# A change to a kernel

A Trainium2 kernel in raw Bass. Each change is traced through the code before it is run; then its result is given, and at the end why.

## The inputs

From the reference program:

~~~python
D_MODEL = 1024
BATCH = 1
SEQ = 512
DEPTH = 1
DEC_BATCH = 8
DEC_SEQ = 8
PAST_LEN = 4096
PAGE_SIZE = 128
N_META = 16
MLA_HEADS = 8
MLA_NOPE = 64
MLA_ROPE = 32
MLA_V = 64
MLA_KV_LORA = 256
MLA_Q_LORA = 768
MLA_SCALE = (MLA_NOPE + MLA_ROPE) ** -0.5
DSA_HEADS = 8
DSA_HEAD_DIM = 64
DSA_SCALE = DSA_HEAD_DIM ** -0.5
IDX_HEADS = 8
IDX_DIM = 64
TOPK_MAX = 256
D_FF = 2816
CONV_W = 3
ROPE_THETA = 10000.0
EPS = 1e-6
Q_BLOCK = 128
NEG_INF = -1e30
MIX_SIZES = (MLA_Q_LORA, MLA_KV_LORA, MLA_ROPE,
             DSA_HEADS * DSA_HEAD_DIM, DSA_HEADS * DSA_HEAD_DIM, DSA_HEADS * DSA_HEAD_DIM,
             IDX_HEADS * IDX_DIM, IDX_DIM, IDX_HEADS, D_MODEL, D_MODEL)
D_IN = (MLA_Q_LORA + MLA_KV_LORA + MLA_ROPE + 3 * DSA_HEADS * DSA_HEAD_DIM
        + IDX_HEADS * IDX_DIM + IDX_DIM + IDX_HEADS + 2 * D_MODEL)
kernel_name = 'mla_dsa_gated_hybrid_step'
~~~

The reference program's inputs, by name, type and shape:

~~~text
x_prompt: float32 [1, 512, 1024]
x_sample: float32 [8, 8, 1024]
cache_mla_ckv: float32 [1, 320, 128, 256]
cache_mla_kpe: float32 [1, 320, 128, 32]
cache_dsa_k: float32 [1, 320, 128, 8, 64]
cache_dsa_v: float32 [1, 320, 128, 8, 64]
cache_idx_k: float32 [1, 320, 128, 64]
state_ffn_conv: float32 [1, 8, 2, 2816]
page_table: int32 [8, 32]
meta_tokens: float32 [16, 1024]
norm1_g: float32 [1, 1024]
w_in: float32 [1, 1024, 5224]
g_q: float32 [1, 768]
g_kv: float32 [1, 256]
w_uq: float32 [1, 768, 8, 96]
w_uk: float32 [1, 256, 8, 64]
w_uv: float32 [1, 256, 8, 64]
w_br_a: float32 [1, 512, 1024]
w_br_b: float32 [1, 512, 1024]
w_o: float32 [1, 1024, 1024]
norm2_g: float32 [1, 1024]
w_ffn_g: float32 [1, 1024, 2816]
w_ffn_u: float32 [1, 1024, 2816]
ffn_conv_w: float32 [1, 3, 2816]
ffn_conv_b: float32 [1, 2816]
w_ffn_d: float32 [1, 2816, 1024]
final_g: float32 [1024]
~~~

## The kernel

This version passes the check below. Parts that the changes do not touch are left out, as marked.

~~~python
from contextlib import ExitStack
import numpy as np
import concourse.bass as bass
import concourse.mybir as mybir
F32 = mybir.dt.float32
I32 = mybir.dt.int32
U32 = mybir.dt.uint32
ACT = mybir.ActivationFunctionType
ALU = mybir.AluOpType
AX = mybir.AxisListType
D = 1024
KD = D // 128
NP = 528
# ... lines 14 to 16 left out
NS = NB * NT
H = 8
# ... lines 19 to 25 left out
NEG = -1e30
# ... lines 27 to 29 left out
DSA_SCALE = 64.0 ** -0.5
TOPK_P = 132
TOPK_S = 256
NTILE = 5
TW = [128, 128, 128, 128, 80]
NCOL = 592
LAST = 576
UP_A = 376
UP_B = NCOL - UP_A
C_CQ, C_CKV, C_KPE, C_QB, C_KB, C_VB, C_QI, C_KI, C_WI, C_GA, C_GB = (
# ... lines 40 to 61 left out
    def sem(self, signal):
        name = SHARED.get(signal, signal)
        if name not in self.sems:
            self.sems[name] = self.ctx.enter_context(self.nc.semaphore(name))
        return self.sems[name]
    def tick(self, signal, *key, by=1):
        name = SHARED.get(signal, signal)
        self.count[name] = self.count.get(name, 0) + by
        assert (signal, *key) not in self.now or not key, (signal, key)
        self.now[(signal, *key)] = self.count[name]
        self.last.sem, self.last.value = self.sem(signal), self.count[name]
        return by
    def upto(self, signal, *key):
        return 1 if self.values is None else self.values[(signal, *key)]
# ... lines 76 to 82 left out
        self.mem, self.at, self.end = mem, start, end
    def take(self, *shape, dtype=F32):
        n = int(np.prod(shape))
        assert self.at + n <= self.end, ("SBUF", shape, self.at + n - self.end)
        v = self.mem[:, self.at:self.at + n]
        self.at += n
        if dtype is not F32:
            v = v.bitcast(dtype)
        if len(shape) == 2:
            v = v.rearrange("p (a b) -> p a b", a=shape[0])
        elif len(shape) == 3:
            v = v.rearrange("p (a b c) -> p a b c", a=shape[0], b=shape[1])
        elif len(shape) == 4:
            v = v.rearrange("p (a b c d) -> p a b c d", a=shape[0], b=shape[1], c=shape[2])
        return v
def token_cols(m):
    return slice(128 * m, 128 * m + TW[m])
def trunk(nc, I, O, scratch, events):
    ctx = ExitStack()
    with ctx:
        S = Signals(nc, ctx, events)
        sem, tick, upto, same, last = S.sem, S.tick, S.upto, S.same, S.last
        mem = ctx.enter_context(nc.sbuf_tensor("mem", [128, 53200], F32))
        PS = ctx.enter_context(nc.psum_tensor("PS", [128, 8, 512], F32))
        K = Region(mem, 0, 31000)
        ident = K.take(128)
# ... lines 109 to 127 left out
        qbT, kbT, vb = K.take(4, NCOL), K.take(4, NCOL), K.take(5, 512)
        ql_s, qpe_s, qi_s = K.take(2, 512), K.take(512), K.take(512)
# ... lines 130 to 151 left out
        T = Region(mem, 53200 - TOPK_S - 64, 53200)
        slot_bias = T.take(TOPK_S)
        new_bias = T.take(8, 8)
        picks_at = A.at
        HALF = PAST // 2
        ROW = HALF + NT
        pick_scores = mem[:, picks_at:picks_at + ROW]
# ... lines 159 to 171 stand in the diff
        rows_at = P.at
        rows = P.take(5, 1024)
        q_wide = P.take(2, 512)
        prod_at = P.at
        prod = P.take(1024)
        v_sums = prod[:, 512:1024]
        dots_k = P.take(16, 64)
# ... lines 179 to 185 stand in the diff
        head_max, head_sum = P.take(8), P.take(8)
        C = Region(mem, K.at, rows_at)
        C2 = Region(mem, heads_at, qb_at)
        C3 = Region(mem, sel_at, picks_at)
        vb_at = qb_at + 2 * 4 * NCOL
# ... lines 191 to 220 left out
        o_mixT = mem[:, heads_at + 8192:heads_at + 8192 + KD * NCOL].rearrange("p (a b) -> p a b", a=KD)
        F1.take(8192 + KD * NCOL - 6 * 2048)
        h2T = mem[:, F1.at:F1.at + KD * NCOL].rearrange("p (a b) -> p a b", a=KD)
        F1.take(5, D)
        x2 = F1.take(5, D)
        hT_at = F2.at
        F2.take(KD, NCOL)
        up_at = F2.at
# ... lines 229 to 235 stand in the diff
        x_norm = mem[:, hT_at:hT_at + 2048].rearrange("p (a b) -> p a b", a=2)
        conv_out = mem[:, K.at:K.at + FF]
        conv_w = mem[:, K.at + FF:K.at + FF + 88]
        conv_rows = mem[:, K.at + FF + 96:K.at + FF + 96 + 128]
        last_two = mem[:, K.at + FF + 256:K.at + FF + 256 + 36].rearrange("p (a b) -> p a b", a=2)
# ... lines 241 to 254 left out
        banks, before = {}, {}
# ... lines 256 to 323 left out
        def load_w(sp, name):
# ... lines 325 to 334 left out
            else:
                at = {"c0": 0, "c1": 512, "g0": C_GA, "g1": C_GB, "g2": C_GA + 512, "g3": C_GB + 512}.get(name)
                at = chunk_at[name][0] if at is None else at
                sp.dma_start(dst, w[:, :, at:at + 512]).then_inc(sem(f"w_{name}_in"), tick(f"w_{name}_in", name, by=16))
# ... lines 339 to 349 left out
        def act_unit(act, u):
# ... lines 351 to 371 left out
            elif kind == "kl":
                act.copy(kT[0:64, :, 512:528], PS[0:64, b[0], 0:128].rearrange("p (h n) -> p h n", h=H)).then_inc(
                    sem("unit_act"), tick("unit_act", *u))
            elif kind == "ql":
                act.copy(ql_s[:, m, :].rearrange("p (b h t) -> p h b t", b=NB, h=H),
                                PS[:, b[0], :].rearrange("p (h b t) -> p h b t", h=H, b=NB)).then_inc(
# ... lines 378 to 384 left out
            elif kind == "gt":
# ... lines 386 to 388 left out
                act.activation(gate_out[:, m % 2, UP_A:NCOL], PS[:, b[1], 0:UP_B], ACT.Sigmoid).then_inc(
                    sem("unit_act"), tick("unit_act", *u))
        def act_turn(act, key):
# ... lines 392 to 394 left out
            cols = token_cols(m)
# ... lines 396 to 426 left out
        def rope(dve, link, dst, src, cos, sin, half):
# ... lines 428 to 430 left out
            wide = lambda t: t.unsqueeze(1).to_broadcast([n, h, t.shape[1]])
# ... lines 432 to 436 left out
        def dve_unit(dve, link, u):
# ... lines 438 to 467 left out
            elif kind == "cq":
# ... lines 469 to 473 left out
                dve.tensor_scalar(small[r, 32 + 2 * m:33 + 2 * m], small[r, 32 + 2 * m:33 + 2 * m], 1.0 / KVL,
                                         EPS, ALU.mult, ALU.add).then_inc(
# ... lines 476 to 486 left out
            elif kind == "uq":
# ... lines 488 to 497 left out
                if m == 4:
                    dve.wait_ge(sem("q_roped"), upto("q_roped", m, 1))
                    dve.wait_ge(sem("turned"), upto("turned", "qi", 4, 2))
                    dve.tensor_copy(dup[0:NS].rearrange("p h (a n) -> p h a n", a=4),
                                           q[0:NS, :, 64:96].unsqueeze(2).to_broadcast([NS, H, 4, 32])).then_inc(
# ... lines 503 to 516 left out
        def pe_unit(pe, u):
# ... lines 518 to 526 left out
            cols = token_cols(m) if kind not in ("kn", "kl", "ql", "wt", "gt") else None
# ... lines 528 to 568 left out
            elif kind == "vm":
                pe.wait_ge(sem("wuv_in"), upto("wuv_in", 0))
                cols = token_cols(m) if m < 4 else slice(LAST, LAST + 16)
                n = 128 if m < 4 else 16
                ins = groups(0, wuv, 2, ckvT, 512)
            elif kind == "gt":
                name = f"g{m // 4}"
                pe.wait_ge(sem(f"w_{name}_in"), upto(f"w_{name}_in", name))
                at = 128 * (m % 4)
# ... lines 578 to 619 left out
        def pe_sturn(pe, key, srcs, width, right=None):
# ... lines 621 to 623 left out
            bank = PS[:, sturn_bank(key), :].rearrange("p (a n) -> p a n", n=width)
# ... lines 625 to 642 left out
        def pe_index_turn(pe, n):
# ... lines 644 to 647 left out
            for i in range(2):
# ... lines 649 to 652 left out
                for q in range(4):
                    at = 128 * (4 * (2 * g + i) + q)
                    ins = pe.transpose(PS[:, 2 + i, 128 * q:128 * q + 128], ik_raw[b % 5][:, at:at + 128], ident)
                ins.then_inc(sem("ik_turned"), tick("ik_turned", n, i))
        def pe_index(pe):
            def dots(n):
# ... lines 659 to 666 left out
                first, second = ikT[:, 2 * (no % 2), :], ikT[:, 2 * (no % 2) + 1, :]
# ... lines 668 to 672 left out
            def weigh(n):
# ... lines 674 to 721 left out
        def dve_index(dve, link):
# ... lines 723 to 739 left out
            dve.tensor_tensor(wb.rearrange("p (b n) -> p b n", b=NB)[:, :, 0:NT],
                              same_t.unsqueeze(1).to_broadcast([128, NB, NT]),
                              PS[:, 4, 0:NB].unsqueeze(2).to_broadcast([128, NB, NT]), ALU.mult).then_inc(
# ... lines 743 to 746 left out
            dve.tensor_tensor(pick_scores[HI, HALF:ROW], PS[HI, 7, 0:NT], causal8[HI], ALU.add).then_inc(
# ... lines 748 to 787 left out
        def sp_heads(sp):
            sp.wait_ge(sem("turned_act"), upto("turned_act", "uq", 4, 1))
            sp.dma_start(scratch["qi"], mem[:, lent_end:qb_at]).then_inc(sem("heads_stored"), tick("heads_stored", by=16))
            sp.dma_start(scratch["qT"], flat(qT)[0:96]).then_inc(sem("heads_stored"), tick("heads_stored", by=16))
            sp.wait_ge(sem("unit_act"), upto("unit_act", "kl", 0))
            sp.dma_start(scratch["kT"], flat(kT)[0:96]).then_inc(sem("heads_stored"), tick("heads_stored", by=16))
            sp.wait_ge(sem("unit_act"), upto("unit_act", "vm", 4))
            sp.dma_start(scratch["vm"][:, 0:2048], flat(vm)[:, 0:2048]).then_inc(
                sem("heads_stored"), tick("heads_stored", by=16))
            sp.dma_start(scratch["vm"][0:16, 2048:2560], flat(vm)[0:16, 2048:2560]).then_inc(
                sem("heads_stored"), tick("heads_stored", by=16))
        def sp_gates(sp):
# ... lines 800 to 802 left out
            for i, (j, ft) in enumerate(gate_tiles):
                sp.wait_ge(sem("unit_act"), upto("unit_act", "gt", i))
                sp.dma_start(scratch["gates"][:, j, ft, :], gate_out[:, i % 2, :]).then_inc(
# ... lines 806 to 827 left out
        def pe_latent(pe):
            phase_a_done(pe)
            def turn(b, k):
# ... lines 831 to 927 left out
        def act_latent(act):
            phase_a_done(act)
            def exp(b):
                row = row_scores[b % 2]
                act.wait_ge(sem("neg_max"), upto("neg_max", b))
                act.activation(row, row, ACT.Exp, bias=col[:, b % 2, 0:1], accum_out=col[:, b % 2, 1:2]).then_inc(
# ... lines 934 to 939 left out
            def dots(b):
# ... lines 941 to 965 left out
                if b == NB - 1:
                    act.dma_start(vb[:, 0:4, :], O["new_v_p"][0, 0, 0:512].rearrange("(m p) h d -> p m (h d)", p=128)
                                  ).then_inc(sem("vb_back"), tick("vb_back", by=16))
                    act.dma_start(flat(qT)[0:96], scratch["qT"]).then_inc(sem("heads_back"), tick("heads_back", by=16))
                    act.dma_start(flat(vm)[:, 0:2048], scratch["vm"][:, 0:2048]).then_inc(
                        sem("heads_back"), tick("heads_back", by=16))
                    act.dma_start(flat(vm)[0:16, 2048:2560], scratch["vm"][0:16, 2048:2560]).then_inc(
                        sem("heads_back"), tick("heads_back", by=16))
            def outputs(b):
# ... lines 975 to 981 left out
                act.activation(st[:, 5:7], st[:, 0:4:2], ACT.Exp, bias=st[:, 4:5], scale=-1.0).then_inc(
# ... lines 983 to 1014 left out
        def find_rows(dve, link, i):
# ... lines 1016 to 1037 left out
            elif i == NPG + 1:
                dve.scalar_tensor_tensor(out=phys[q], in0=phys[q], scalar=float(PAGE), in1=off_f[q],
                                                op0=ALU.mult, op1=ALU.add).then_inc(
# ... lines 1041 to 1044 left out
            elif i < NPG + 2 + NT:
                j = i - NPG - 2
                link(dve.tensor_scalar(hit[q], off_f[q], float(j), None, ALU.is_equal))
                link(dve.tensor_reduce(new_hit[q, j:j + 1], hit[q], AX.X, ALU.max))
            else:
# ... lines 1050 to 1055 stand in the diff
            dve.tensor_tensor(fold, ident[:, 0:64], ident[:, 64:128], ALU.add).then_inc(
                sem("fold_ready"), tick("fold_ready"))
# ... lines 1058 to 1073 left out
            for b in range(NB):
                row, cm, cl = row_scores[b % 2], chunk_max[:, b % 2, :], col[:, b % 2, :]
                for c in range(5):
                    at = 5 * b + c + 1
# ... lines 1078 to 1083 left out
                    if c < 4:
                        dve.wait_ge(sem("scored"), upto("scored", b, c))
                        dve.tensor_reduce(cm[:, c:c + 1], row[:, 512 * c:512 * c + 512], AX.X, ALU.max).then_inc(
# ... lines 1087 to 1089 left out
                dve.scalar_tensor_tensor(out=row[0:64, HALF:ROW], in0=PS[0:64, 0, 0:NT],
                                                scalar=MLA_SCALE, in1=causal8[0:64], op0=ALU.mult, op1=ALU.add).then_inc(
                    sem("new_scored"), tick("new_scored", b))
                dve.wait_ge(last.sem, last.value)
                link(dve.tensor_reduce(cm[:, 4:5], row[:, HALF:ROW], AX.X, ALU.max))
                link(dve.tensor_reduce(cl[:, 11:12], cm, AX.X, ALU.max))
                dve.tensor_scalar(cl[:, 0:1], cl[:, 11:12], -1.0, None, ALU.mult).then_inc(
                    sem("neg_max"), tick("neg_max", b))
            top(NB - 1)
# ... lines 1099 to 1130 stand in the diff
        pturn_no = {t: i + 1 for i, t in enumerate(pturns)}
        def q_cols(m):
            return slice(128 * m, 128 * m + 128) if m < 4 else slice(LAST, LAST + 16)
        def scores_at(g):
            b = banks_p[g]
            return PS[:, b[0], :] if len(b) == 1 else PS[:, b[0]:b[0] + 2, :].rearrange("p a b -> p (a b)")
        def group_read(eng, g):
            eng.wait_ge(sem("relu_p_done" if g[0] == "i" else "masked"), upto("relu_p_done" if g[0] == "i" else "masked", g))
# ... lines 1139 to 1142 left out
        def pe_prompt(pe):
            phase_c_done(pe)
            def score(x):
                kind, m, i = x
                cols = [(slice(0, min(KEYS[m], 512)),) * 2]
# ... lines 1148 to 1157 left out
                for to, key_cols in cols:
                    for g in heads_of(x):
                        h = g[2]
                        par = slice(64 * (h % 2), 64 * (h % 2) + 64)
                        if kind == "i":
                            q, keys = qiT[par, h // 2, q_cols(m)], kiT[par]
                        elif kind == "b":
                            q, keys = qbT[par, h // 2, q_cols(m)], kbT[par, h // 2]
                        else:
                            q, keys = qT[0:96, h, q_cols(m)], kT[0:96, h]
# ... lines 1168 to 1170 left out
            def turn(t, srcs):
# ... lines 1172 to 1174 left out
                bank = PS[:, 4 + n % 2, :]
                at = 0
# ... lines 1177 to 1183 left out
            def turn_probs(g):
# ... lines 1185 to 1187 left out
                turn(("P", g), [probs[0:w, n % 4, a:a + k] for a, k in tiles_of(m)])
            def weigh(x):
# ... lines 1190 to 1192 left out
                pe.wait_ge(sem("pturn_out"), upto("pturn_out", ("P", heads_of(x)[1])))
                if n >= 4:
                    pe.wait_ge(sem("o_out"), upto("o_out", pairs_p[n - 4]))
# ... lines 1196 to 1216 left out
            def weigh_rows(x):
# ... lines 1218 to 1226 left out
                for f in range(2):
                    for p in range(4):
                        ins = pe.matmul(PS[32 * p:32 * p + H, 1, 128 * i:128 * i + 128], p_sel[:, f, q, :],
                                        v[:, f, 128 * p:128 * p + 128], start=f == 0, stop=f == 1)
# ... lines 1231 to 1239 stand in the diff
            act.wait_ge(sem("heads_stored"), upto("heads_stored"))
            act.dma_start(flat(kT)[0:96], scratch["kT"]).then_inc(sem("heads_back"), tick("heads_back", by=16))
            act.dma_start(mem[:, lent_end:qb_at], scratch["qi"]).then_inc(sem("qi_back"), tick("qi_back", by=16))
            phase_c_done(act)
            act.copy(oT_a[:, :, 512:512 + NS], oT_s)
# ... lines 1245 to 1255 left out
            def exp(g):
# ... lines 1257 to 1260 left out
                act.activation(probs[0:w, n % 4, 0:KEYS[m]], probs[0:w, n % 4, 0:KEYS[m]], ACT.Exp,
                                      bias=st[:, 0:1], scale=-1.0, accum_out=st[:, 2:3]).then_inc(
# ... lines 1263 to 1270 left out
            def out(g):
# ... lines 1272 to 1275 left out
                if n >= 4:
                    act.wait_ge(sem("o_done"), upto("o_done", pair_of(steps_p[n - 4])))
                bank = PS[:, 4 + pturn_no[t] % 2, :]
# ... lines 1279 to 1283 left out
            def output_out(x):
                kind, m, i = x
                w, n = QW[m], pair_no[x]
                act.wait_ge(sem("o_done"), upto("o_done", x))
                act.copy((oT_a if kind == "a" else oT_b)[:, i, q_cols(m)],
# ... lines 1289 to 1295 stand in the diff
                    for g in heads_of(x):
                        exp(g)
                    for q in [q for q in range(3, NS, 4) if v_step[q] == n]:
# ... lines 1299 to 1313 left out
        def dve_prompt(dve, link):
            phase_c_done(dve)
            def invert(g):
# ... lines 1317 to 1319 left out
                dve.reciprocal(st[:, 3:4], st[:, 2:3]).then_inc(sem("inverted_p"), tick("inverted_p", g))
# ... lines 1321 to 1326 left out
            added = 0
            def add_rows(g):
                dve.wait_ge(sem("v_turned"), upto("v_turned", g))
                dve.wait_ge(sem("o_new_out"), upto("o_new_out"))
                c = slice(4 * g, 4 * g + 4)
                for par in range(2):
                    r = slice(64 * par, 64 * par + 64)
                    ins = dve.tensor_tensor(oT_b[r, :, 512 + 4 * g:516 + 4 * g],
                                            PS[r, 3, :].rearrange("p (q n) -> p n q", q=4)[:, par:par + 103:34, :],
                                            prod[r, 0:512].rearrange("p (a b q) -> p b a q", a=4, b=2)[:, par, :, c],
                                            ALU.add)
                ins.then_inc(sem("o_b_out"), tick("o_b_out", g))
            dve.wait_ge(sem("mask_in"), upto("mask_in"))
            dve.memset(score_acc[:, 0:4], DUMMY)
            def sum_index(g):
                kind, m, h = g
                w, keys = QW[m], KEYS[m]
# ... lines 1344 to 1356 left out
                if h == H - 1:
# ... lines 1358 to 1360 left out
                    link(dve.tensor_tensor(acc[:, d:keys], acc[:, d:keys], wide_tri[0:w, 512:512 + keys - d],
                                           ALU.add))
            def mask_scores(g):
                kind, m, h = g
                w, keys, n = QW[m], KEYS[m], step_no[g]
                if kind == "a" or m == 0:
# ... lines 1367 to 1373 stand in the diff
                    dve.wait_ge(sem("pturned"), upto("pturned", ("P", steps_p[n - 4])))
                dve.tensor_tensor_reduce(probs[0:w, n % 4, 0:keys], scores_at(g)[0:w, 0:keys], mask, scale, -NEG,
                                                ALU.add, ALU.min, stat[0:w, n % 6, 0:1]).then_inc(
                    sem("masked"), tick("masked", g))
            def pick(g):
                kind, m, h = g
                w, keys = QW[m], KEYS[m]
                rounds = TOPK_P // 8 + 1
                all_s = score_acc[0:w, 0:4 + keys]
                for _ in range(rounds * h // H, rounds * (h + 1) // H):
# ... lines 1384 to 1396 stand in the diff
                for g in heads_of(x):
                    mask_scores(g)
                if picking:
                    pick(heads_of(x)[0])
# ... lines 1401 to 1408 stand in the diff
                    add_rows(added)
                    added += 1
            for g in range(added, NS // 4):
                add_rows(g)
            same(("o_b_ready",), ("o_b_out", NS // 4 - 1))
        def score_rows(dve, q):
# ... lines 1415 to 1418 left out
            dve.tensor_tensor(k, k, q_wide[:, q % 2, :].unsqueeze(1).to_broadcast([128, 2, 512]), ALU.mult).then_inc(
                sem("k_used"), tick("k_used", q))
            dve.wait_ge(last.sem, last.value)
            dve.tensor_reduce(dots_k[:, :, q], rows[:, q % 5, :].rearrange("p (a d) -> p a d", d=64), AX.X, ALU.add).then_inc(
                sem("k_scored"), tick("k_scored", q))
        def sp_prompt(sp):
            phase_c_done(sp)
            wait_stored(sp, "vb")
            sp.dma_start(vb_last[0:16], O["new_v_p"][0, 0, 512:528].rearrange("l h d -> l (h d)")).then_inc(
# ... lines 1428 to 1442 left out
                                      bass.IndirectOffsetOnAxis(ap=row_no[:, f, q:q + 1], axis=0)).then_inc(
                    sem(f"rows_in{q % 5}"), tick(f"rows_in{q % 5}", *((name, q) if f else ()), by=16))
# ... lines 1445 to 1467 stand in the diff
            for h in range(H):
                p = h // 2
                ins = pe.matmul(PS[:, 7, 64 * h:64 * h + 64], vb[0:NS, 4, 128 * p:128 * p + 128], p_new[0:NS, h, :],
                                start=True, stop=True)
            ins.then_inc(sem("o_new_done"), tick("o_new_done"))
# ... lines 1473 to 1479 stand in the diff
                                PS[:, f, :].rearrange("p (h q) -> p h q", h=H)).then_inc(
                    sem("sel_out"), tick("sel_out", f))
            act.wait_ge(sem("sel_turned"), upto("sel_turned", 2))
            act.copy(p_new[0:NS], PS[0:NS, 2, :].rearrange("p (h q) -> p h q", h=H)).then_inc(
                sem("sel_out"), tick("sel_out", 2))
            act.wait_ge(sem("o_new_done"), upto("o_new_done"))
# ... lines 1486 to 1515 stand in the diff
        up_pieces = [(kind, p) for p in range(NF // 2) for kind in ("g", "u")]
        down_pieces = [(n, p) for n in range(2) for p in range(6)]
        pieces = [("up", x) for x in up_pieces] + [("down", x) for x in down_pieces]
        piece_no = {x: i for i, x in enumerate(pieces)}
        def piece_slot(x):
            return w_slots[:, piece_no[x] % 6, :]
        def x_rows(m):
            if m == 0:
                return [(slice(0, NM), None), (slice(NM, 128), slice(0, 128 - NM))]
            if m < 4:
                return [(slice(0, 128), slice(128 * m - NM, 128 * m + 128 - NM))]
            return [(slice(NS, NS + 16), slice(512 - NM, 512))]
        def load_back(sp, u):
# ... lines 1529 to 1535 stand in the diff
                sem(f"gates_in{i % 4}"), tick(f"gates_in{i % 4}", u, by=16))
        def sp_merge(sp):
            br = [I[x][0].rearrange("(k p) n -> p k n", p=128) for x in ("w_br_a", "w_br_b")]
            for u in mix_units[0:4]:
                load_back(sp, u)
            sp.wait_ge(sem("o_done"), upto("o_done", ("a", 3, H // 2 - 1)))
            for n in range(2):
# ... lines 1543 to 1548 stand in the diff
                sp.dma_start(w_out[:, n], I["w_o"][0].rearrange("(k p) n -> p k n", p=128)
                                    [:, :, 512 * n:512 * n + 512]).then_inc(
                    sem("w_out_in"), tick("w_out_in", by=16))
            for m in range(NTILE):
                for part, src in x_rows(m):
                    rows_in = I["meta_tokens"] if src is None else I["x_prompt"][0, src, :]
# ... lines 1555 to 1568 stand in the diff
                if 4 <= i < 6:
                    sp.wait_ge(sem("out_dots"), upto("out_dots", (1, 4)))
# ... lines 1571 to 1592 left out
            for m in range(NTILE):
                sp.wait_ge(sem("y_ready"), upto("y_ready", m))
                for part, dst in x_rows(m):
                    if dst is not None:
                        sp.dma_start(O["y_prompt"][0, dst, :], x2[part, m, :]).then_inc(
# ... lines 1598 to 1604 left out
        def pe_merge(pe):
            for g in groups_p[-3:]:
                group_read(pe, g)
            for t in pturns[-2:]:
# ... lines 1609 to 1625 stand in the diff
                for j in range(2):
                    if m >= 2:
# ... lines 1628 to 1648 left out
        def pe_ffn(pe):
            pe.transpose(PS[:, 6, 0:88], conv_rows[0:88], ident[0:88, 0:88]).then_inc(
# ... lines 1651 to 1653 left out
            def last_rows(f):
# ... lines 1655 to 1657 left out
                pe.transpose(PS[0:18, 7, 0:128], last_two[:, f % 2, :], ident).then_inc(
                    sem("conv_turned"), tick("conv_turned", f))
            for f in range(NF):
# ... lines 1661 to 1665 left out
                pe.transpose(PS[:, 6, 0:16], conv_state[0:16, 128 * f:128 * f + 128], ident[0:16, 0:16]).then_inc(
# ... lines 1667 to 1712 left out
        def act_merge(act):
# ... lines 1714 to 1723 left out
            for f in range(NF + 1):
                if f < NF:
# ... lines 1726 to 1742 left out
                    act.copy(cp[:, 514:530], PS[:, b + 2, 576 - UP_A:UP_B]).then_inc(
# ... lines 1744 to 1768 left out
        def mean(dve, m, name):
            dve.wait_ge(sem(name + "_squared"), upto(name + "_squared", m))
            dve.tensor_scalar(small[0:TW[m], m:m + 1], small[0:TW[m], m:m + 1], 1.0 / D, EPS, ALU.mult,
                                     ALU.add).then_inc(
                sem(name + "_mean"), tick(name + "_mean", m))
# ... lines 1774 to 1793 stand in the diff
                    dve.wait_ge(sem("out_dots"), upto("out_dots", (n, m)))
                    x = x2[0:TW[m], m, 512 * n:512 * n + 512]
                    dve.tensor_tensor(x, x, PS[0:TW[m], 4 + 2 * (m % 2) + n, :], ALU.add).then_inc(
# ... lines 1797 to 1820 left out
            for f in range(NF):
# ... lines 1822 to 1849 left out
                dve.tensor_tensor(upT[:, f, 576:592], sg[:, 512:NP], tail[:, 576 - UP_A:UP_B], ALU.mult).then_inc(
                    sem("gated"), tick("gated", f))
            for n in range(2):
                for m in range(NTILE):
                    dve.wait_ge(sem("y_dots"), upto("y_dots", n, m))
                    x = x2[0:TW[m], m, 512 * n:512 * n + 512]
                    dve.tensor_tensor(x, x, PS[0:TW[m], (5 * n + m) % 8, :], ALU.add).then_inc(
# ... lines 1857 to 1868 left out
        def _(sp):
            sp.dma_start(ident, I["c_ident"]).then_inc(sem("ident_in"), tick("ident_in", by=16))
# ... lines 1871 to 1966 left out
        def _(dve):
# ... lines 1968 to 1977 left out
            for m in range(NTILE):
                r = slice(0, TW[m])
                dve.wait_ge(sem("x_squared"), upto("x_squared", m))
                dve.tensor_scalar(small[r, m:m + 1], small[r, m:m + 1], 1.0 / D, EPS, ALU.mult, ALU.add).then_inc(
# ... lines 1982 to 2012 left out
        def _(pe):
            pe.wait_ge(sem("ident_in"), upto("ident_in"))
            def turn(key, srcs, name="turned"):
# ... lines 2016 to 2018 left out
                bank = PS[:, turn_bank[key], :].rearrange("p (a n) -> p a n", a=4)
# ... lines 2020 to 2066 left out
    def link(ins):
        ins.then_inc(S.sem("chain_dve"), S.tick("chain_dve"))
        eng.wait_ge(S.last.sem, S.last.value)
# ... lines 2070 to 2072 left out
def flat(v):
    return v.rearrange("p a b -> p (a b)")
# ... lines 2075 to 2126 left out
~~~

## The check

Each version is built for the chip and then run in the instruction-level simulator with its race detector on. The run must end, and the outputs must be finite and agree with the reference within bounds. A version can fail by a data race, a semaphore race, a deadlock, NaN or inf, wrong values, a read of memory that it has not written, or a refusal by the build. The simulator fills memory that was never written with NaN and refuses most reads of bytes that still belong to an earlier tile.

## Change 1, to the kernel above

~~~diff
--- before.py
+++ after.py
@@ -159,13 +159,14 @@
         assert picks_at + ROW <= 53200 - TOPK_S - 64
         P = Region(mem, K.at, 53200 - TOPK_S - 64)
         oT_a, oT_b = P.take(4, NCOL), P.take(4, NCOL)
-        P.take(368)
+        P.take(112)
         score_acc = P.take(4 + NP)
-        mask_s = P.take(NP)
+        mask_last, mask_1, mask_3 = P.take(NP), P.take(256), P.take(512)
+        mask_of = {4: mask_last, 1: mask_1, 2: mask_last, 3: mask_3}
         probs = P.take(4, NP)
         probs_T = P.take(4, 512)
         relu_p = P.take(2, NP)
-        vb_last = P.take(512)
+        vb_last = qpe_s
         wi_last = P.take(8)
         stat = P.take(6, 4)
         top8_p = P.take(8)
@@ -179,7 +180,9 @@
         sel_at = P.at
         p_sel = P.take(2, 64, 8)
         p_new = P.take(8, 64)
-        s_sel = P.take(H, TOPK_S + NS)
+        s_sel_at = P.at
+        s_sel = P.take(H // 2, TOPK_S + NS)
+        P.take(4 * NCOL - (H // 2) * (TOPK_S + NS))
         page, phys, hit = picked_up, picked_at, picked_at_up
         row_no = mem[:, picks_at + ROW:picks_at + ROW + 128].bitcast(U32).rearrange("p (a b) -> p a b", a=2)
         wide_tri = mem[:, tables_at:tables_at + 640]
@@ -229,7 +232,7 @@
         upT = F2.take(NF, NCOL)
         branch_w = [[w_slots[:, 2 * n + j, :] for j in range(2)] for n in range(2)]
         conv_state = F2.take(FF)
-        gates = flat(s_sel)[:, 0:4 * NCOL].rearrange("p (a b) -> p a b", a=4)
+        gates = mem[:, s_sel_at:s_sel_at + 4 * NCOL].rearrange("p (a b) -> p a b", a=4)
         F4 = Region(mem, hT_at, hT_at + KD * NCOL)
         conv_in, conv_sum, conv_sig = F4.take(2, 610), F4.take(2, NCOL), F4.take(2, NCOL)
         g_row = F4.take(D)
@@ -1050,6 +1053,8 @@
                 link(dve.tensor_tensor(new_bias[q], same_b[q].unsqueeze(2).to_broadcast([NS, 8, 8]),
                                        new_hit[q].unsqueeze(1).to_broadcast([NS, 8, 8]), ALU.mult))
                 link(dve.tensor_scalar(new_bias[q], new_bias[q], 1.0, -NEG, ALU.subtract, ALU.mult))
+                link(dve.tensor_copy(new_bias[NS:128], new_bias[q]))
+                link(dve.tensor_copy(slot_bias[NS:128], slot_bias[q]))
         def dve_latent(dve, link):
             phase_a_done(dve)
             dve.memset(flat3(qpe_z), 0.0).then_inc(sem("zeroed"), tick("zeroed"))
@@ -1099,32 +1104,46 @@
             divide(NB - 1)
         KEYS = [128, 256, 384, 512, NP]
         QW = [128, 128, 128, 128, 16]
-        TILES_P = [4, 0, 1, 2, 3]
-        pairs_p = [(kind, m, i) for m in TILES_P for kind in ("ab" if m else "ba") for i in range(H // 2)]
+        TILES_P = [("a", 4), ("b", 4), ("a", 1), ("a", 0), ("a", 2), ("b", 0), ("a", 3), ("b", 1), ("b", 2), ("b", 3)]
+        pairs_p = [(kind, m, i) for kind, m in TILES_P for i in range(H // 2)]
         pair_no = {x: n for n, x in enumerate(pairs_p)}
         heads_of = lambda x: [(x[0], x[1], 2 * x[2]), (x[0], x[1], 2 * x[2] + 1)]
         pair_of = lambda g: (g[0], g[1], g[2] // 2)
         steps_p = [g for x in pairs_p for g in heads_of(x)]
         step_no = {g: i for i, g in enumerate(steps_p)}
         v_cost = [{4: 0, 0: 3, 1: 5, 2: 6, 3: 8}[x[1]] for x in pairs_p]
+        late = 4 * TILES_P.index(("b", 1))
+        parts = [(ft, c) for ft in range(KD) for c in range(2)]
+        parts_at = {late + 4 + n: parts[2 * n:2 * n + 2] for n in range(8)}
+        part_cols = [slice(0, UP_A), slice(UP_A, NCOL)]
         v_upto = [NS * sum(v_cost[:n + 1]) // sum(v_cost) for n in range(len(pairs_p))]
         v_step = {q: next(n for n in range(len(pairs_p)) if v_upto[n] > q) for q in range(NS)}
-        index_pair = {8 * t + 4 + i: ("i", TILES_P[t + 1], i) for t in range(4) if TILES_P[t + 1] for i in range(4)}
-        pe_order = [("score", ("i", TILES_P[0], i)) for i in range(4)]
+        index_pair = {4 * TILES_P.index(host) + i: ("i", m, i)
+                      for host, m in ((("b", 4), 1), (("a", 0), 2), (("b", 0), 3)) for i in range(4)}
+        pe_order = [("score", ("i", 4, i)) for i in range(4)]
         for n, x in enumerate(pairs_p + [None] * 2):
             if x:
                 pe_order.append(("score", x))
+                if n in parts_at:
+                    pe_order.append(("part", parts_at[n][0]))
                 pe_order += [("v", (q,)) for q in range(NS) if v_step[q] == n]
             if n >= 2:
                 pe_order.append(("weigh", pairs_p[n - 2]))
             if n in index_pair:
                 pe_order.append(("score", index_pair[n]))
+            if n in parts_at:
+                pe_order.append(("part", parts_at[n][1]))
             if 1 <= n < len(pairs_p) + 1:
                 pe_order += [("turn", g) for g in heads_of(pairs_p[n - 1])]
         groups_p = [g for what, x in pe_order if what == "score" for g in heads_of(x)]
         banks_p, bank_before = {}, {}
         for n, g in enumerate(groups_p):
-            banks_p[g] = [2 * (n % 2), 2 * (n % 2) + 1] if g[1] == 4 else [(0, 2, 7)[n % 3]]
+            if g[1] == 4:
+                banks_p[g] = [2 * (n % 2), 2 * (n % 2) + 1]
+            elif g[0] == "b" and pair_no[pair_of(g)] >= late:
+                banks_p[g] = [(0, 7)[n % 2]]
+            else:
+                banks_p[g] = [(0, 2, 7)[n % 3]]
             bank_before[g] = [e for e in (next((e for e in groups_p[n - 1::-1] if b in banks_p[e]), None)
                                           for b in banks_p[g]) if e] if n else []
         pturns = [("P", g) for what, g in pe_order if what == "turn"]
@@ -1231,9 +1250,24 @@
                 ins.then_inc(sem("v_used"), tick("v_used", q))
                 if i == 0 and g:
                     turn_v(g - 1)
+            def part(x):
+                ft, c = x
+                pe.wait_ge(sem(f"branch_w_in{ft // 4}"), upto(f"branch_w_in{ft // 4}"))
+                if x == parts[0]:
+                    group_read(pe, [g for g in groups_p if 2 in banks_p[g]][-1])
+                    pe.wait_ge(sem("o_out"), upto("o_out", ("a", 3, H // 2 - 1)))
+                else:
+                    before = parts[parts.index(x) - 1]
+                    pe.wait_ge(sem("mixed"), upto("mixed", before[0], 0, before[1]))
+                w = branch_w[ft // 4][0][:, :, 128 * (ft % 4):128 * (ft % 4) + 128]
+                cols = part_cols[c]
+                for k in range(4):
+                    ins = pe.matmul(PS[:, 2, 0:cols.stop - cols.start], w[:, k, :], oT_a[:, k, cols],
+                                    start=k == 0, stop=k == 3)
+                ins.then_inc(sem("branch_dots"), tick("branch_dots", ft, 0, c))
             pe_sparse(pe)
             for kind, g in pe_order:
-                {"score": score, "turn": turn_probs, "weigh": weigh, "v": weigh_rows}[kind](g)
+                {"part": part, "score": score, "turn": turn_probs, "weigh": weigh, "v": weigh_rows}[kind](g)
             turn_v(NS // 4 - 1)
         def act_prompt(act):
             act.wait_ge(sem("o_lat_done"), upto("o_lat_done", NB - 1))
@@ -1289,7 +1323,7 @@
                                 PS[:, 6, 128 * (n % 4):128 * (n % 4) + w]).then_inc(
                     sem("o_out"), tick("o_out", x))
             for n in range(4):
-                for g in heads_of(("i", TILES_P[0], n)):
+                for g in heads_of(("i", 4, n)):
                     relu(g)
             for n, x in enumerate(pairs_p + [None] * 2):
                 if x:
@@ -1367,7 +1401,7 @@
                     d = 512 - min(128 * m, 512)
                     mask = wide_tri[0:w, d:d + keys]
                 else:
-                    mask = mask_s[0:w, 0:keys]
+                    mask = mask_of[m][0:w, 0:keys]
                 scale = -MLA_SCALE if kind == "a" else -DSA_SCALE
                 dve.wait_ge(sem("scored_p"), upto("scored_p", g))
                 if n >= 4:
@@ -1384,13 +1418,23 @@
                     link(dve.max(top8_p[0:w], all_s))
                     link(dve.match_replace(all_s, top8_p[0:w], all_s, TAKEN))
                 if h == H - 1:
-                    link(dve.tensor_scalar(mask_s[0:w, 0:keys], score_acc[0:w, 4:4 + keys], -2e38, NEG,
+                    mask = mask_of[m]
+                    link(dve.tensor_scalar(mask[0:w, 0:keys], score_acc[0:w, 4:4 + keys], -2e38, NEG,
                                            ALU.is_gt, ALU.mult))
                     d = min(128 * m, 512)
-                    link(dve.tensor_tensor(mask_s[0:w, d:keys], mask_s[0:w, d:keys],
+                    link(dve.tensor_tensor(mask[0:w, d:keys], mask[0:w, d:keys],
                                            wide_tri[0:w, 512:512 + keys - d], ALU.add))
+            def mix_part(x):
+                ft, c = x
+                i = mix_no[ft, 0]
+                if c == 0:
+                    dve.wait_ge(sem(f"gates_in{i % 4}"), upto(f"gates_in{i % 4}", (ft, 0)))
+                dve.wait_ge(sem("branch_dots"), upto("branch_dots", ft, 0, c))
+                cols = part_cols[c]
+                dve.tensor_tensor(o_mixT[:, ft, cols], gates[:, i % 4, cols], PS[:, 2, 0:cols.stop - cols.start],
+                                  ALU.mult).then_inc(sem("mixed"), tick("mixed", ft, 0, c))
             for n in range(4):
-                for g in heads_of(("i", TILES_P[0], n)):
+                for g in heads_of(("i", 4, n)):
                     sum_index(g)
             for n, x in enumerate(pairs_p):
                 picking = x[0] == "a" and x[1]
@@ -1401,8 +1445,12 @@
                 if n in index_pair:
                     for g in heads_of(index_pair[n]):
                         sum_index(g)
+                if n in parts_at:
+                    mix_part(parts_at[n][0])
                 for g in heads_of(x):
                     invert(g)
+                if n in parts_at:
+                    mix_part(parts_at[n][1])
                 if picking:
                     pick(heads_of(x)[1])
                 while 4 * added + 4 < NS and v_step[4 * added + 4] < n:
@@ -1445,23 +1493,23 @@
         def pe_sparse(pe):
             for h in range(H):
                 par = slice(64 * (h % 2), 64 * (h % 2) + 64)
-                ins = pe.matmul(PS[0:NS, 4 + h % 2, 64 * (h // 2):64 * (h // 2) + 64], qbT[par, h // 2, 512:512 + NS],
+                ins = pe.matmul(PS[par, 4 + h % 2, 64 * (h // 2):64 * (h // 2) + 64], qbT[par, h // 2, 512:512 + NS],
                                 kbT[par, h // 2, 512:512 + NS], start=True, stop=True)
             ins.then_inc(sem("new_dots"), tick("new_dots"))
             pe.wait_ge(sem("k_scored"), upto("k_scored", NS - 1))
-            for i in range(4):
-                for n in range(4):
-                    ins = pe.transpose(PS[0:NS, i, 128 * n:128 * n + 128], dots_k[:, 4 * i + n, :], ident)
-                ins.then_inc(sem("dots_turned"), tick("dots_turned", i))
+            for f in range(2):
+                for p in range(H // 2):
+                    a = H * f + 2 * p
+                    ins = pe.transpose(PS[:, f, 128 * p:128 * p + 128],
+                                       dots_k[:, a:a + 2, :].rearrange("p a q -> p (a q)"), ident)
+                ins.then_inc(sem("dots_turned"), tick("dots_turned", f))
             pe.wait_ge(sem("sel_probs"), upto("sel_probs"))
             for f in range(2):
-                for h in range(H):
-                    ins = pe.transpose(PS[:, f, 64 * h:64 * h + 64], s_sel[0:NS, h, 128 * f:128 * f + 128],
-                                       ident[0:NS, 0:NS])
+                for p in range(H // 2):
+                    ins = pe.transpose(PS[:, f, 128 * p:128 * p + 128], s_sel[:, p, 128 * f:128 * f + 128], ident)
                 ins.then_inc(sem("sel_turned"), tick("sel_turned", f))
-            for h in range(H):
-                ins = pe.transpose(PS[0:NS, 2, 64 * h:64 * h + 64], s_sel[0:NS, h, TOPK_S:TOPK_S + NS],
-                                   ident[0:NS, 0:NS])
+            for p in range(H // 2):
+                ins = pe.transpose(PS[0:NS, 2, 128 * p:128 * p + 128], s_sel[:, p, TOPK_S:TOPK_S + NS], ident)
             ins.then_inc(sem("sel_turned"), tick("sel_turned", 2))
             for f in range(3):
                 pe.wait_ge(sem("sel_out"), upto("sel_out", f))
@@ -1473,7 +1521,7 @@
             pe.wait_ge(sem("o_new_out"), upto("o_new_out"))
         def act_sparse(act):
             act.wait_ge(sem("sel_shifted"), upto("sel_shifted"))
-            act.activation(s_sel[0:NS], s_sel[0:NS], ACT.Exp).then_inc(sem("sel_exped"), tick("sel_exped"))
+            act.activation(s_sel, s_sel, ACT.Exp).then_inc(sem("sel_exped"), tick("sel_exped"))
             for f in range(2):
                 act.wait_ge(sem("sel_turned"), upto("sel_turned", f))
                 act.copy(p_sel[:, f].rearrange("p q h -> p h q"),
@@ -1486,30 +1534,29 @@
             act.wait_ge(sem("k_scored"), upto("k_scored", NS - 1))
             act.copy(prod[:, 0:512], PS[:, 7, :]).then_inc(sem("o_new_out"), tick("o_new_out"))
         def dve_sparse(dve, link):
-            q = slice(0, NS)
             dve.wait_ge(sem("new_dots"), upto("new_dots"))
-            bias = new_bias[q].rearrange("p a b -> p (a b)").unsqueeze(1).to_broadcast([NS, 4, NS])
             for par in range(2):
-                dve.scalar_tensor_tensor(out=s_sel[q, par:H:2, TOPK_S:TOPK_S + NS],
+                q = slice(NS * par, NS * par + NS)
+                bias = new_bias[q].rearrange("p a b -> p (a b)").unsqueeze(1).to_broadcast([NS, 4, NS])
+                dve.scalar_tensor_tensor(out=s_sel[q, :, TOPK_S:TOPK_S + NS],
                                          in0=PS[q, 4 + par, 0:256].rearrange("p (h k) -> p h k", h=4),
                                          scalar=DSA_SCALE, in1=bias, op0=ALU.mult, op1=ALU.add)
-            for i in range(4):
-                f, h0 = i // 2, 4 * (i % 2)
-                dve.wait_ge(sem("dots_turned"), upto("dots_turned", i))
-                link(dve.scalar_tensor_tensor(out=s_sel[q, h0:h0 + 4, 128 * f:128 * f + 128],
-                                              in0=PS[q, i, :].rearrange("p (h k) -> p h k", h=4), scalar=DSA_SCALE,
-                                              in1=slot_bias[q, 128 * f:128 * f + 128].unsqueeze(1)
-                                              .to_broadcast([NS, 4, 128]), op0=ALU.mult, op1=ALU.add))
-            wide = lambda v: v[q].unsqueeze(2).to_broadcast([NS, H, TOPK_S + NS])
-            link(dve.tensor_reduce(head_max[q], s_sel[q], AX.X, ALU.max))
-            dve.tensor_tensor(s_sel[q], s_sel[q], wide(head_max), ALU.subtract).then_inc(
+            for f in range(2):
+                dve.wait_ge(sem("dots_turned"), upto("dots_turned", f))
+                link(dve.scalar_tensor_tensor(out=s_sel[:, :, 128 * f:128 * f + 128],
+                                              in0=PS[:, f, :].rearrange("p (h k) -> p h k", h=4), scalar=DSA_SCALE,
+                                              in1=slot_bias[:, 128 * f:128 * f + 128].unsqueeze(1)
+                                              .to_broadcast([128, 4, 128]), op0=ALU.mult, op1=ALU.add))
+            wide = lambda v: v.unsqueeze(2).to_broadcast([128, 4, TOPK_S + NS])
+            link(dve.tensor_reduce(head_max[:, 0:4], s_sel, AX.X, ALU.max))
+            dve.tensor_tensor(s_sel, s_sel, wide(head_max[:, 0:4]), ALU.subtract).then_inc(
                 sem("sel_shifted"), tick("sel_shifted"))
             dve.wait_ge(sem("sel_exped"), upto("sel_exped"))
-            link(dve.tensor_reduce(head_sum[q], s_sel[q], AX.X, ALU.add))
-            link(dve.reciprocal(head_sum[q], head_sum[q]))
-            dve.tensor_tensor(s_sel[q], s_sel[q], wide(head_sum), ALU.mult).then_inc(
+            link(dve.tensor_reduce(head_sum[:, 0:4], s_sel, AX.X, ALU.add))
+            link(dve.reciprocal(head_sum[:, 0:4], head_sum[:, 0:4]))
+            dve.tensor_tensor(s_sel, s_sel, wide(head_sum[:, 0:4]), ALU.mult).then_inc(
                 sem("sel_probs"), tick("sel_probs"))
-        mix_units = [(ft, j) for ft in range(KD) for j in range(2)]
+        mix_units = [(ft, j) for j in range(2) for ft in range(KD)]
         mix_no = {x: i for i, x in enumerate(mix_units)}
         branch_w = [[b.rearrange("p (k n) -> p k n", k=4) for b in half] for half in branch_w]
         w_out = mem[:, rows_at:rows_at + 8192].rearrange("p (n k c) -> p n k c", n=2, k=KD)
@@ -1529,7 +1576,8 @@
             ft, j = u
             i = mix_no[u]
             if i >= 4:
-                sp.wait_ge(sem("mixed"), upto("mixed", *mix_units[i - 4]))
+                ft0, j0 = mix_units[i - 4]
+                sp.wait_ge(sem("mixed"), upto("mixed", ft0, j0, 1))
             else:
                 sp.wait_ge(sem("o_new_done"), upto("o_new_done"))
             sp.dma_start(gates[:, i % 4, :], scratch["gates"][:, j, ft, :]).then_inc(
@@ -1543,6 +1591,8 @@
                 for i in range(2):
                     sp.dma_start(branch_w[n][i], br[i][:, :, 512 * n:512 * n + 512]).then_inc(
                         sem(f"branch_w_in{n}"), tick(f"branch_w_in{n}", by=16))
+            for u in mix_units[4:12]:
+                load_back(sp, u)
             sp.wait_ge(sem("o_b_ready"), upto("o_b_ready"))
             sp.wait_ge(sem("o_out"), upto("o_out", pairs_p[-1]))
             for n in range(2):
@@ -1555,14 +1605,14 @@
                     sp.dma_start(x2[part, m, :], rows_in).then_inc(sem("x_back"), tick("x_back", by=16))
             sp.dma_start(x2[0:NS, 4, :], I["x_sample"].rearrange("b t d -> (b t) d")).then_inc(
                 sem("x_back"), tick("x_back", by=16))
-            for u in mix_units[4:]:
+            for u in mix_units[12:]:
                 load_back(sp, u)
-            sp.wait_ge(sem("branch_dots"), upto("branch_dots", *mix_units[-1]))
+            sp.wait_ge(sem("branch_dots"), upto("branch_dots", *mix_units[-1], 1))
             sp.dma_start(conv_rows[0:66], I["ffn_conv_w"][0].rearrange("j (f p) -> (j f) p", p=128)).then_inc(
                 sem("conv_in"), tick("conv_in", by=16))
             sp.dma_start(conv_rows[66:88], I["ffn_conv_b"].rearrange("a (f p) -> (a f) p", p=128)).then_inc(
                 sem("conv_in"), tick("conv_in", by=16))
-            sp.wait_ge(sem("mixed"), upto("mixed", *mix_units[-1]))
+            sp.wait_ge(sem("mixed"), upto("mixed", *mix_units[-1], 1))
             sp.dma_start(conv_state[0:16], I["state_ffn_conv"][0].rearrange("b j f -> (b j) f")).then_inc(
                 sem("conv_in"), tick("conv_in", by=16))
             for i, x in enumerate(pieces):
@@ -1609,17 +1659,17 @@
                 pe.wait_ge(sem("pturn_out"), upto("pturn_out", t))
             pe.wait_ge(sem("o_out"), upto("o_out", pairs_p[-1]))
             pe.wait_ge(sem("o_b_ready"), upto("o_b_ready"))
-            for i, (ft, j) in enumerate(mix_units):
-                pe.wait_ge(sem(f"branch_w_in{ft // 4}"), upto(f"branch_w_in{ft // 4}"))
-                if i >= 3:
-                    pe.wait_ge(sem("mixed"), upto("mixed", *mix_units[i - 3]))
+            for ft, j in mix_units[KD:]:
+                i = mix_no[ft, j]
+                ft0, j0 = mix_units[i - 3]
+                pe.wait_ge(sem("mixed"), upto("mixed", ft0, j0, 1))
                 w = branch_w[ft // 4][j][:, :, 128 * (ft % 4):128 * (ft % 4) + 128]
                 for bank, c in zip(mix_banks(i), (slice(0, UP_A), slice(UP_A, NCOL))):
                     for k in range(4):
-                        ins = pe.matmul(PS[:, bank, 0:c.stop - c.start], w[:, k, :], (oT_a, oT_b)[j][:, k, c],
+                        ins = pe.matmul(PS[:, bank, 0:c.stop - c.start], w[:, k, :], oT_b[:, k, c],
                                         start=k == 0, stop=k == 3)
-                ins.then_inc(sem("branch_dots"), tick("branch_dots", ft, j))
-            pe.wait_ge(sem("mixed"), upto("mixed", *mix_units[-1]))
+                ins.then_inc(sem("branch_dots"), tick("branch_dots", ft, j, 1))
+            pe.wait_ge(sem("mixed"), upto("mixed", *mix_units[-1], 1))
             pe.wait_ge(sem("w_out_in"), upto("w_out_in"))
             def h2_turn(m):
                 pe.wait_ge(sem("x_normed"), upto("x_normed", m))
@@ -1774,20 +1824,15 @@
         def mix(dve, link, ft, j):
             i = mix_no[ft, j]
             dve.wait_ge(sem(f"gates_in{i % 4}"), upto(f"gates_in{i % 4}", (ft, j)))
-            dve.wait_ge(sem("branch_dots"), upto("branch_dots", ft, j))
+            dve.wait_ge(sem("branch_dots"), upto("branch_dots", ft, j, 1))
             g, o = gates[:, i % 4, :], o_mixT[:, ft, :]
             first, second = mix_banks(i)
-            to = g if j else o
-            dve.tensor_tensor(to[:, 0:UP_A], g[:, 0:UP_A], PS[:, first, 0:UP_A], ALU.mult)
-            ins = dve.tensor_tensor(to[:, UP_A:NCOL], g[:, UP_A:NCOL], PS[:, second, 0:UP_B], ALU.mult)
-            if j == 0:
-                ins.then_inc(sem("mixed"), tick("mixed", ft, j))
-                return
-            link(ins)
-            dve.wait_ge(sem("mixed"), upto("mixed", ft, 0))
-            dve.tensor_tensor(o, o, g, ALU.add).then_inc(sem("mixed"), tick("mixed", ft, j))
+            dve.tensor_tensor(g[:, 0:UP_A], g[:, 0:UP_A], PS[:, first, 0:UP_A], ALU.mult)
+            link(dve.tensor_tensor(g[:, UP_A:NCOL], g[:, UP_A:NCOL], PS[:, second, 0:UP_B], ALU.mult))
+            dve.wait_ge(sem("mixed"), upto("mixed", ft, 0, 1))
+            dve.tensor_tensor(o, o, g, ALU.add).then_inc(sem("mixed"), tick("mixed", ft, j, 1))
         def dve_merge(dve, link):
-            for u in mix_units:
+            for u in mix_units[KD:]:
                 mix(dve, link, *u)
             def add_x(m):
                 for n in range(2):
~~~

### Trace

1. The diff, in order.
- Region P: pad 368 becomes 112, `mask_s` becomes three buffers, and `vb_last` aliases `qpe_s`.
- `s_sel` halves to (4, 320) with a pad; `gates` is taken at `s_sel_at`.
- `find_rows` copies `new_bias` and `slot_bias` to partitions 64 to 127.
- `TILES_P` becomes ten (kind, tile) entries. `parts_at`, a new `index_pair` and banks (0, 7) for late groups are added.
- PE `part` writes bank 2 and increments `branch_dots`. DVE `mix_part` reads it and increments `mixed`.
- The sparse scores are packed two heads per 128 partitions.
- `mix_units` runs j-major, `load_back` is split, and the merge handles only j=1.

2. Space. Before: 368+532+528+512 = 1940 words through the changed takes. After: 112+532+528+256+512 = 1940. So `rows_at` and `prod_at` stay put. `s_sel` was 2560; now 1280 + (2368-1280) = 2368, which holds `gates` (4*592 = 2368). P shrinks by 192 words.

3. Is a mask overwritten too early? Pairs: a4 0-3, b4 4-7, a1 8-11, a0 12-15, a2 16-19, b0 20-23, a3 24-27, b1 28-31, b2 32-35, b3 36-39. `mask_last` is written in a4, read in b4, rewritten in a2 and read in b2. `mask_1` (256 = KEYS[1]) goes from a1 to b1, and `mask_3` (512) from a3 to b3. `score_acc`: index 1 is summed in b4 and picked in a1; index 2 in a0, picked in a2; index 3 in b0, picked in a3. No overlap.

4. `vb_last = qpe_s`: the load follows `phase_c_done(sp)`. The body of that helper is left out. `qpe_s` belongs to the sample attention, so nothing printed contradicts the alias.

5. Sparse packing. The matmul for odd h reads partitions 64-127 and writes `PS[par, 5, ...]`, 64 partitions from 64. The transposes take `dots_k[:, a:a+2, :]`, 128 columns, giving output partition 64*par+q for head 2p+par. The second transposes put column 128p+64par+q, exactly the `(h q)` that `act_sparse` reads. The bias rows for partitions 64-127 are written by the two linked copies. Every column of `s_sel` is written (0-255 and 256-319). The max, sum and multiply use 4 columns of `head_max`/`head_sum` per partition, correct for the packing.

6. Bank 2. `late` = 4*7 = 28; groups from pair 28 on use banks 0 and 7. The first part waits for the last group in bank 2. Banks 4, 5 serve `turn`, 6 the outputs, 1 `weigh_rows`, 3 the v turns. Each later part waits for `mixed` of its predecessor. No bank conflict appears.

7. Storage behind the parts. `branch_w` loads wait for `o_done` of ("a",3,3), and the first part waits for `o_out` of it, so the a-side heads are dead. The index queries are last read in pair 23. `load_back` of units 4-11 waits for `mixed` of units 0-7, all produced in pairs 32-39; each slot reuse is four units later.

8. Do the waits form a cycle? PE per pair n≥32: score(n), part0(n), v rows of n, weigh(n-2), part1(n), turns(n-1). DVE: mask(n), part0 mix, invert(n), part1 mix, then `while 4 * added + 4 < NS and v_step[4 * added + 4] < n:` add_rows. Plain chain first: part1(32) needs the mix of part0(32), behind mask(32), whose score is issued. part0(33) needs mix part1(32), behind invert(32), which needs ACT's exp(32). That holds.

9. Now the v rows. Costs sum to 8*(0+3+5+6+8) = 176. Cumulative after pairs 27 to 39: 100, 105, 110, 115, 120, 126, 132, 138, 144, 152, 160, 168, 176. `v_upto` = 64*cum//176: 36, 38, 40, 41, 43, 45, 48, 50, 52, 55, 58, 61, 64. Hence `v_step[40]`=30, `v_step[44]`=32, `v_step[48]`=34, `v_step[52]`=36, `v_step[56]`=37, `v_step[60]`=38.

10. `if i == 0 and g: turn_v(g - 1)` places turn_v(10) in PE pair 32, (11) in 34, (12) in 36, (13) in 37, (14) in 38. On DVE, add_rows(k) comes at the end of pair v_step[4k+4]+1: k=9 in 31, 10 in 33, 11 in 35, 12 in 37, 13 in 38.

11. `add_rows` reads the same columns of `PS[r, 3, :]`, bank 3, for every g, so the turn is single buffered: turn_v(13) must wait until add_rows(12) has read. The body of `turn_v` is left out. Could the order come from elsewhere? add_rows(12) is the tail of DVE's pair 37, after mask(37) and both mixes, so no wait PE has made up to score(37) or part0(37) covers it. The old order had the same pair 37 figures (last eight pairs cost 8 each: v_upto 55 at 36, 58 at 37), so the passing code needed an explicit wait reaching `o_b_out` 12 before those transposes. The PSUM page of the Trainium skill makes a PE write beside a VectorE read of one bank and quadrant a collision, which a race-checked pass excludes.

12. Follow pair 37. turn_v(10) in 32 needs add_rows(9) from 31: fine. turn_v(11) in 34 needs 33's, turn_v(12) in 36 needs 35's: fine. turn_v(13) in PE pair 37 waits for add_rows(12). DVE reaches add_rows(12) only after `mix_part(parts_at[n][1])` with parts_at[37] = [(5,0),(5,1)]. That waits for `branch_dots` (5,0,1), which PE issues after weigh(35), behind the v rows of pair 37. PE stands on DVE and DVE on PE. Before the change DVE needed only mask and invert of 37, fed by score(37) and ACT, so it was free to proceed.

13. Remaining places. For j=1, `mix_banks` is left out; but `pe_merge` waits for `o_b_ready`, whose increment follows all mix parts in DVE's order, so bank 2 is free. `mixed` (ft,0,1) precedes the accumulation into `o_mixT`.

14. Weighing. Layout, masks, sparse packing and bank 2 trace clean. The cycle at pair 37 depends only on printed orders plus the bank 3 reuse wait, unseen but required. It does not depend on timing. The forecast is that PE and DVE stop in pair 37, with SP and the others behind them: a deadlock.

Verdict before the run: it deadlocks (chance of passing: 10 in 100).

### Result

The version deadlocked.

~~~text
DeadlockException: Deadlock detected!
simulate(): machine quiescent with 42 timeline(s) still parked — deadlock:
  core 0 I-12121: parked on SemWait { wait: SyncWait { sync_type: semaphore, id: 163, ant_name: Some("o_b_out"), wait_mode: sem_ge_imm, wait_value: Some(13), wait_reg: None }, receive_overhead_ns: 29 }
  core 0 I-1598: parked on SemWait { wait: SyncWait { sync_type: semaphore, id: 206, ant_name: Some("v_used"), wait_mode: sem_ge_imm, wait_value: Some(58), wait_reg: None }, receive_overhead_ns: 8 }
  core 0 I-331: parked on SemWait { wait: SyncWait { sync_type: semaphore, id: 162, ant_name: Some("mixed"), wait_mode: sem_ge_imm, wait_value: Some(12), wait_reg: None }, receive_overhead_ns: 0 }
[cut]
~~~

## Trying a fix

Steps 9 to 12 found this cycle. `o_b_out` parked at 13 is `turn_v(13)` waiting for `add_rows(12)`; `mixed` parked at 12 is the `(5, 0, 1)` that DVE cannot produce in pair 37. The message is cut after three waits. The repair must put `add_rows` ahead of `mix_part(parts_at[n][1])`.

~~~diff
--- before.py
+++ after.py
@@ -1450,6 +1450,4 @@
                 for g in heads_of(x):
                     invert(g)
-                if n in parts_at:
-                    mix_part(parts_at[n][1])
                 if picking:
                     pick(heads_of(x)[1])
@@ -1457,4 +1455,6 @@
                     add_rows(added)
                     added += 1
+                if n in parts_at:
+                    mix_part(parts_at[n][1])
             for g in range(added, NS // 4):
                 add_rows(g)
~~~

In pair 37 `add_rows(12)` then needs only `turn_v(12)` from PE pair 36 and the work up to `invert`, so `turn_v(13)` can run and the second part follows. Pair 38 has the same shape with `add_rows(13)` and `turn_v(14)`, and the move covers it. Tick order within `mixed` and `o_b_out` stays, and no storage moves. The risk left is a race or wrong values in the merge, or wrong values in the packed scores, which the deadlock would have hidden. Chance of passing: 84 in 100.

The patched version passed the check.

The pass confirms that the crossed waits are gone and that no further fault showed in the check; the patched version was not run on a chip. It cures the fault and gives up early second mixes: pairs 33, 35 and 39, which were in no cycle, also wait for `add_rows` first. "The repair must put `add_rows` ahead" is too strong: PE could likely issue `parts_at[n][1]` before the pair's v rows, untested.

## Why change 1 failed

The rule comes from the code: engines that issue in order deadlock when each one's next wait is for work that stands behind the other's wait. Before the change the same `add_rows` sat behind only the masks and `invert` of its pair, and PE's later work fed neither. A chip would hang too; not run.

The trace in hindsight. Step 12 decided it, built on the counts of steps 9 and 10, which a recount bears out. Step 11 inferred the `o_b_out` wait because the body of `turn_v` is left out, and the message settled it. Step 4 rested on the left-out `phase_c_done`, and step 13 on the left-out `mix_banks`. The failing run stopped before the merge; the patched version ran through it and passed, which raises no objection to either.

To carry over. When a wait on another engine is inserted ahead of work that the other engine itself waits for, such as the read that frees a bank or a buffer, tabulate for each loop trip which releases each in-order engine has issued before the new wait. Include the trips into which the cost-based schedule packs the most rows, here pairs 33 and 36 to 39 among those that carry a part.
